# A change to a kernel

A Trainium2 kernel in raw Bass. Each change is traced through the code before it is run; then its result is given, and at the end why.

## The inputs

From the reference program:

~~~python
D_MODEL = 1024
BATCH = 1
SEQ = 512
DEPTH = 2
DEC_BATCH = 8
DEC_SEQ = 4
PAST_LEN = 4096
PAGE_SIZE = 128
D_FF = 2816
ML_HEADS = 4
ML_DK = 128
ML_DV = D_MODEL // ML_HEADS
GLA_HEADS = 4
GLA_DK = 128
GLA_DV = D_MODEL // GLA_HEADS
GLA_RANK = 16
GLA_TAU = 16.0
LRU_WIDTH = D_MODEL
LRU_BLOCKS = 8
LRU_BW = LRU_WIDTH // LRU_BLOCKS
LRU_C = 8.0
CONV_W = 4
CHUNK = 64
N_BRANCH = 3
EPS = 1e-6
ML_QK = ML_HEADS * ML_DK
GLA_QK = GLA_HEADS * GLA_DK
SPLITS = (ML_QK, ML_QK, D_MODEL, D_MODEL, 2 * ML_HEADS, GLA_QK, GLA_QK, D_MODEL, D_MODEL, GLA_RANK, LRU_WIDTH, LRU_WIDTH, N_BRANCH * D_MODEL)
D_IN = ML_QK * 2 + D_MODEL * 2 + 2 * ML_HEADS + GLA_QK * 2 + D_MODEL * 2 + GLA_RANK + LRU_WIDTH * 2 + N_BRANCH * D_MODEL
kernel_name = 'hybrid_mlstm_gla_rglru_macaron_step'
F32 = jnp.float32
~~~

The reference program's inputs, by name, type and shape:

~~~text
x_prompt: float32 [1, 512, 1024]
x_sample: float32 [8, 4, 1024]
state_mlstm_C: float32 [2, 8, 4, 256, 128]
state_mlstm_n: float32 [2, 8, 4, 128]
state_mlstm_m: float32 [2, 8, 4]
state_gla_S: float32 [2, 8, 4, 128, 256]
state_lru_h: float32 [2, 8, 1024]
state_lru_conv: float32 [2, 8, 3, 1024]
norm_ffn1: float32 [2, 1024]
w_ffn1_in: float32 [2, 1024, 5632]
w_ffn1_out: float32 [2, 2816, 1024]
norm_mix: float32 [2, 1024]
w_in: float32 [2, 1024, 11288]
b_ml_if: float32 [2, 8]
g_ml_norm: float32 [2, 1024]
w_gla_lr2: float32 [2, 16, 512]
b_gla_gate: float32 [2, 512]
g_gla_norm: float32 [2, 1024]
w_conv: float32 [2, 4, 1024]
b_conv: float32 [2, 1024]
w_lru_a: float32 [2, 8, 128, 128]
b_lru_a: float32 [2, 1024]
w_lru_i: float32 [2, 8, 128, 128]
b_lru_i: float32 [2, 1024]
lru_lambda: float32 [2, 1024]
w_out: float32 [2, 1024, 1024]
norm_ffn2: float32 [2, 1024]
w_ffn2_in: float32 [2, 1024, 5632]
w_ffn2_out: float32 [2, 2816, 1024]
norm_final: float32 [1024]
~~~

## The kernel

This version passes the check below. Parts that the changes do not touch are left out, as marked.

~~~python
from contextlib import ExitStack
import concourse.bass as bass
from concourse import mybir
F32 = mybir.dt.float32
F32R = mybir.dt.float32r
I32 = mybir.dt.int32
ALU = mybir.AluOpType
ACT = mybir.ActivationFunctionType
ds = bass.ds
P = 128
D = 1024
KT = D // P
DEPTH = 2
T = 512
SEQS, TS = 8, 4
NS = SEQS * TS
N = T + NS
HALF = N // 2
FF = 2816
HEADS = 4
DK = 128
DV = D // HEADS
C = 128
NC = T // C
EPS = 1e-6
NEG = -1e30
LEVELS = [64, 32, 16, 8, 4, 2, 1]
NL = len(LEVELS)
NLS = 2
FF_HALVES = [12, 10]
assert sum(FF_HALVES) * P == FF
W_SLOT = 2048
FFN_BLOCKS = sum(FF_HALVES) + 2 * KT
FFN_TILES = 2 * sum(FF_HALVES) + 2 * KT
HEAD_BLOCKS, HEAD_TILES = 4, 8
LRU_BLOCKS, LRU_TILES = 3, 6
MIX_BLOCKS = 2 * HEADS * HEAD_BLOCKS + KT // 2 * LRU_BLOCKS
GATE_TILES = 2
MIX_TILES = GATE_TILES + 2 * HEADS * HEAD_TILES + KT // 2 * LRU_TILES
OUT_BLOCKS, OUT_TILES = KT // 2, KT
BLK_MIX = FFN_BLOCKS
BLK_OUT = BLK_MIX + MIX_BLOCKS
BLK_FFN2 = BLK_OUT + OUT_BLOCKS
LAYER_BLOCKS = BLK_FFN2 + FFN_BLOCKS
TILE_MIX = FFN_TILES
TILE_OUT = TILE_MIX + MIX_TILES
TILE_FFN2 = TILE_OUT + OUT_TILES
LAYER_TILES = TILE_FFN2 + FFN_TILES
V_MIX, V_FFN2, V_NEXT, V_GML, V_GGLA = 0, 8, 16, 24, 32
V_CONV, V_BCONV, V_BA, V_BI, V_LAM, V_BGLA = 40, 72, 80, 88, 96, 104
V_COLS = 108
V_FIRST = DEPTH * V_COLS
V_ALL = V_FIRST + KT
GATE_W = KT * P
STORES = 2 + HEADS * 3 + HEADS * 2 + 4
def spread(ap, dim, n):
    shape = list(ap.shape)
    shape[dim] = n
    return ap.broadcast_to(shape)
class Chain:
    def __init__(self, eng, sem, ready):
        self.eng, self.sem, self.ready, self.n = eng, sem, ready, 0
        self.spare = eng.alloc_register(f"{sem.name}_spare")
        eng.reg_mov(self.spare, 1)
    def hold(self):
        self.eng.reg_alu(self.spare, self.spare, 1, ALU.max)
    def end(self):
        self.eng.wait_ge(self.ready, self.spare)
    def restart(self):
        self.hold()
        self.eng.sem_clear(self.sem)
        self.n = 0
    def link(self, ins):
        self.n += 1
        ins.then_inc(self.sem, 1)
        self.eng.wait_ge(self.sem, self.n)
CONST_LOADS = 9
def trunk(nc, x_T, w_up1, w_down1, w_mix, w_gates, w_o, w_up2, w_down2, vec, b_if, w_lr2, w_ra, w_ri, consts, level_masks,
          m0, c0, n0, s0, h0, conv0, o_y, o_pc, o_pm, o_ps, o_ph, o_pconv,
          o_sc, o_sn, o_sm, o_ss, o_sh, o_sconv, rows_dram):
    with ExitStack() as ctx:
        def sb(name, shape, dt=F32, where=ctx):
            return where.enter_context(nc.sbuf_tensor(name, shape, dt))
        def sem(name):
            return ctx.enter_context(nc.semaphore(name))
# ... lines 86 to 92 left out
        V = sb("vectors", [P, V_ALL])
        ones = sb("ones", [P, P])
        ident = sb("ident", [P, P])
        eps_t = sb("eps_t", [P, 1])
# ... lines 97 to 106 left out
        nc8 = sb("nc8", [P, DEPTH * KT])
        masks = sb("masks", [P, NL, P], I32)
        neg_p = sb("neg_p", [P, P])
        neg_s = sb("neg_s", [NS, NS])
        seqm = sb("seqm", [NS, SEQS])
        reset = sb("reset", [P, N])
        bif = sb("bif", [HEADS, DEPTH, 2])
        m0t = sb("m0t", [HEADS, DEPTH, SEQS])
        t8 = sb("t8", [P, SEQS])
        m_out = sb("m_out", [HEADS, 1 + SEQS])
        ff = ExitStack()
        hh = sb("hh", [P, FF_HALVES[0], N], F32R, ff)
        hl = sb("hl", [P, FF_HALVES[0], N], F32R, ff)
        gwh, gwl = (t[:, FF_HALVES[1]:FF_HALVES[0], :].rearrange("p t n -> p (t n)")[:, 0:GATE_W] for t in (hh, hl))
        gs = sb("gs", [P, N], where=ff)
        us = sb("us", [P, N], where=ff)
        sg = sb("sg", [P, N], where=ff)
        hp = sb("hp", [P, N], where=ff)
        ff.close()
        merged = sb("merged", [P, KT, N])
        heads = ExitStack()
        qT = sb("qT", [P, N], where=heads)
        kT = sb("kT", [P, N], where=heads)
        qs = sb("qs", [P, N], where=heads)
        val = sb("val", [P, NC + 1, DV + P], where=heads)
        seven = sb("seven", [P, NL, N], where=heads)
        wS = sb("wS", [P, N], where=heads)
        Kw = sb("Kw", [P, NC, P], where=heads)
        Kts = sb("Kts", [NS, P], where=heads)
        Kws = sb("Kws", [NS, SEQS, P], where=heads)
        Cst = sb("Cst", [P, NC, DV + P], where=heads)
        CS = sb("CS", [P, SEQS, DV], where=heads)
        nS = sb("nS", [P, 2, SEQS], where=heads)
        qn = sb("qn", [P, NS], where=heads)
        hsq = sb("hsq", [P, 2, N], where=heads)
        Hh = sb("Hh", [P, 2, N], where=heads)
        Gm = sb("Gm", [P, 2, N], where=heads)
        tg = sb("tg", [P, N], where=heads)
        cols = sb("cols", [P, 8], where=heads)
        lr2 = sb("lr2", [P, P], where=heads)
        heads.close()
        lru = ExitStack()
        mh = sb("mh", [P, KT, N], F32R, lru)
        ml = sb("ml", [P, KT, N], F32R, lru)
        lxp = sb("lxp", [P, 2, T + 3], where=lru)
        lxs = sb("lxs", [P, 2, SEQS, TS + 3], where=lru)
        xc = sb("xc", [P, 2, N], where=lru)
        ii = sb("ii", [P, 2, N], where=lru)
        tt = sb("tt", [P, 2, N], where=lru)
        hseq = sb("hseq", [P, 2, N], where=lru)
        lyg = sb("lyg", [P, 2, N], where=lru)
        wra = sb("wra", [P, KT // 2, P], where=lru)
        wri = sb("wri", [P, KT // 2, P], where=lru)
        h0t = sb("h0t", [P, KT, SEQS], where=lru)
        cv0 = sb("cv0", [P, KT, SEQS, 3], where=lru)
# ... lines 162 to 166 left out
        def psum(name, shape):
            return ctx.enter_context(nc.psum_tensor(name, shape, F32))
        pair = [psum("stream_a", [P, 2, 512]), psum("stream_b", [P, 2, 512])]
        Q = psum("mix", [P, 4, 512])
# ... lines 171 to 176 left out
        tile_free = sem("tile_free")
# ... lines 178 to 194 left out
        state_stored = sem("state_stored")
# ... lines 196 to 200 left out
        a_si, a_exin, a_ex = sem("a_si"), sem("a_exp_in"), sem("a_exp")
        a_scores, a_kw, a_u, a_c = sem("a_scores"), sem("a_weights"), sem("a_update"), sem("a_state")
        a_den, a_out, a_h, a_us = sem("a_denominator"), sem("a_out"), sem("a_h"), sem("a_sample_update")
        a_mean, a_hc, a_sq, a_sqs = sem("a_mean"), sem("a_centred"), sem("a_squares"), sem("a_square_sum")
# ... lines 205 to 218 left out
        RB, SI, EM, Ex = seven[:, 0:4, :], seven[:, 4, :], seven[:, 5, :], seven[:, 6, :]
# ... lines 220 to 222 left out
        def halves(ap):
            return ap.rearrange("p (a b) -> p a b", a=2)
        def banks(p):
            return p[:, :, 0:HALF]
        block = ctx.enter_context(nc.Block())
        @block.sync
        def _(sp):
            sp.dma_start(V[:], vec).then_inc(vec_loaded, 16)
            def load(n, slot, src):
                sp.wait_ge(split_done, n + 1)
                width = src.shape[1]
                sp.dma_start(stage[:, slot, 0:width], src).then_inc(block_loaded[slot], 16)
            def ffn(L, first, w_up, w_down, gates=False):
                n = L * LAYER_BLOCKS + first
                up = down = 0
# ... lines 238 to 266 left out
        def _(pool):
# ... lines 268 to 273 left out
            def split(half_n, through, slot, width):
                pool.wait_ge(block_loaded[slot], half_n * 16 + 16)
                pool.wait_ge(tile_done, through + 2)
                chain.hold()
                w = stage[:, slot, 0:width]
                chain.link(pool.tensor_tensor(wh[:, slot, 0:width], w, spread(zero_t[:], 1, width), ALU.add))
                pool.tensor_tensor(wl[:, slot, 0:width], stage[:, slot, 0:width],
                                   wh[:, slot, 0:width].bitcast(F32), ALU.subtract).then_inc(split_done, 1)
            def run(L, first, blocks, width, first_tile, tiles_each, ahead, before=None):
                half = L * (LAYER_BLOCKS // 2) + first // 2
                t = L * LAYER_TILES + first_tile
                last = t if before is None else L * LAYER_TILES + before
                chain.restart()
                split(half, last - ahead, 0, width)
                split(half, last, 1, width)
                with pool.Fori(1, blocks // 2) as i:
                    chain.restart()
                    for j in range(2):
                        split(half + i, t + (i * 2 + (j - 1)) * tiles_each, j, width)
            def gate_weights(L, free):
                pool.wait_ge(gate_loaded, L * 16 + 16)
                pool.wait_ge(tile_done, L * LAYER_TILES + (free + 2))
                chain.restart()
                chain.link(pool.tensor_tensor(gwh, gstage[:], spread(zero_t[:], 1, GATE_W), ALU.add))
                pool.tensor_tensor(gwl, gstage[:], gwh.bitcast(F32), ALU.subtract).then_inc(gate_split, 1)
            def ffn(L, first, first_tile, ahead, gates=False):
                for half, tiles in enumerate(FF_HALVES):
                    run(L, first, tiles, 2 * D, first_tile, 2, ahead)
                    if gates and half == 1:
                        gate_weights(L, first_tile)
                    run(L, first + tiles, KT, tiles * P, first_tile + 2 * tiles, 1, 2)
                    ahead = 1
                    first += tiles + KT
                    first_tile += 2 * tiles + KT
# ... lines 308 to 315 left out
        def _(pe):
            def three_pass(out, lhs, rhs, first, last):
                (lh, ll), (rh, rl) = lhs, rhs
                for a, b, f, z in ((lh, rh, first, False), (ll, rh, False, False), (lh, rl, False, last)):
                    mm = [pe.matmul(out(h), a(h), b(h), start=f, stop=z) for h in range(2)]
                return mm[-1]
            def block_ready(n):
                pe.wait_ge(split_done, n + 3)
# ... lines 324 to 341 left out
            def norm_squares():
                pe.wait_ge(const_loaded, 16 * CONST_LOADS)
                for h in range(2):
                    mm = pe.matmul(Q[:, h, 0:HALF], ones[:], acc[:, h * HALF:(h + 1) * HALF], start=True, stop=True)
                return mm
            def ffn_in_block(L, n, t, j, norm=None):
                block_ready(n)
                tile(t, 0, KT, 2 * P, 0, weights=(wh[:, j], wl[:, j]), fresh=norm)
                if norm is not None:
                    pe.wait_ge(acc_ready, norm)
                    norm_squares().then_inc(norm_sum, 1)
                tile(t + 1, 1, KT, 2 * P, P, weights=(wh[:, j], wl[:, j]))
            def ffn(L, first, first_tile, h_base, norm):
# ... lines 355 to 357 left out
                for half, tiles in enumerate(FF_HALVES):
# ... lines 359 to 367 left out
                    with pe.Fori(0, KT // 2) as i:
                        for j in range(2):
                            block_ready(i * 2 + (n + j))
                            tile(i * 2 + (t + j), j, tiles, P, 0, act=(hh, hl), weights=(wh[:, j], wl[:, j]),
                                 late=lambda left: pe.wait_ge(h_done, hd - left))
                    n, t = n + KT, t + KT
            def value_tiles(t, j):
                for which, starts in enumerate(([c * C for c in range(NC)], [N - C])):
                    pe.wait_ge(tile_free, t + which + 1)
                    for c, tok in enumerate(starts):
                        out = pair[which][:, c // 2, c % 2 * DV:(c % 2 + 1) * DV]
                        for k in range(KT):
                            for a, b, f, z in ((xh, wh, k == 0, False), (xl, wh, False, False),
                                               (xh, wl, False, k == KT - 1)):
                                mm = pe.matmul(out, a[:, k, tok:tok + C], b[:, j, k * DV:(k + 1) * DV],
                                               start=f, stop=z)
                    mm.then_inc(tile_done, 1)
            def pair_block(n, t, j, after_first=None):
                block_ready(n)
                tile(t, 0, KT, 2 * P, 0, weights=(wh[:, j], wl[:, j]))
                if after_first:
                    after_first()
                tile(t + 1, 1, KT, 2 * P, P, weights=(wh[:, j], wl[:, j]))
            def gate_block(L):
                pe.wait_ge(gate_split, L + 1)
                tile(L * LAYER_TILES + (TILE_MIX + 1), 1, KT, P, 0, weights=(gwh, gwl), count=GATE_TILES,
                     fresh=L * (3 * KT) + 2 * KT)
                pe.wait_ge(acc_ready, L * (3 * KT) + 2 * KT)
                norm_squares()
                for c in range(NC + 1):
                    tok = c * C if c < NC else N - C
                    mm = pe.matmul(Q[:, 2, c:c + 1], acc[:, tok:tok + C], ones[:, 0:1], start=True, stop=True)
                mm.then_inc(norm_sum, 1)
            def sample_states(b_, v, out_col, lhs_of):
                for s_ in range(SEQS):
                    mm = pe.matmul(Q[:, b_, out_col + s_ * TS:out_col + (s_ + 1) * TS], lhs_of(s_, v),
                                   qs[:, T + s_ * TS:T + (s_ + 1) * TS], start=False, stop=s_ == SEQS - 1,
                                   skip_group_check=True)
                return mm
            def sample_updates(pair_, b_, done):
                for e in range(2):
                    mm = pe.matmul(Q[:, b_, e * DV:(e + 1) * DV], Kws[:, 2 * pair_ + e, :], val[0:NS, NC, 0:DV],
                                   start=True, stop=True)
                mm.then_inc(done, 1)
            def column_sum(src, b_, done):
                for h in range(2):
                    mm = pe.matmul(Q[:, b_ + h, 0:HALF], ones[:], src[:, h * HALF:(h + 1) * HALF], start=True, stop=True)
                mm.then_inc(done, 1)
            def mlstm_head(L, i):
                B = L * HEADS + i
# ... lines 418 to 420 left out
                pair_block(n, t, 0)
                block_ready(n + 1)
                value_tiles(t + 2, 1)
                pe.wait_ge(tile_free, t + 4)
                pe.wait_ge(root_done, L * (2 * HEADS) + i + 1)
                pe.wait_ge(head_samples, taken)
                for c in range(NC):
                    sl = slice(c * C, (c + 1) * C)
                    pe.matmul(Q[:, 0, sl], kT[:, sl], qT[:, sl], start=True, stop=True)
                for c in range(NC):
                    sl = slice(c * C, (c + 1) * C)
                    pe.transpose(Q[:, 1, sl], kT[:, sl], ident[:])
                sm = slice(T, N)
                pe.matmul(Q[0:NS, 2, 0:NS], kT[:, sm], qT[:, sm], start=True, stop=True)
                pe.transpose(Q[0:NS, 2, NS:NS + P], kT[:, sm], ident[:])
                pe.wait_ge(a_rows, B * 16 + 16)
                for c in range(NC + 1):
                    m = C if c < NC else NS
                    mm = pe.matmul(Q[0:m, 2, 200 + c:201 + c], RB[0:1, 3, c * C:c * C + m], ones[0:1, 0:1],
                                   start=True, stop=True)
                mm.then_inc(a_scores, 1)
                def updates():
                    pe.wait_ge(a_kw, B + 1)
                    for c in range(NC):
                        pe.matmul(Q[:, c, 0:DV + P], Kw[:, c, :], val[:, c, :], start=True, stop=True).then_inc(a_u, 1)
                pair_block(n + 2, t + 4, 0, updates)
                def over_chunks(v):
                    vs = slice(v * P, (v + 1) * P)
                    for c in range(NC):
                        sl = slice(c * C, (c + 1) * C)
                        mm = pe.matmul(Q[:, v, sl], val[:, c, vs], wS[:, sl], start=True, stop=c == 0)
                        if c:
                            mm = pe.matmul(Q[:, v, sl], Cst[:, c - 1, vs], qs[:, sl], start=False, stop=True)
                    return mm
                pe.wait_ge(a_c, B * NC + NC)
                over_chunks(2)
                pe.wait_ge(a_cs, B * 32 + 32)
                for v in range(3):
                    pe.matmul(Q[:, 3, v * NS:(v + 1) * NS], val[0:NS, NC, v * P:(v + 1) * P], wS[0:NS, sm],
                              start=True, stop=False, skip_group_check=True)
                    if v < 2:
                        sample_states(3, v, v * NS, lambda s_, v_: CS[:, s_, v_ * P:(v_ + 1) * P])
                pe.matmul(Q[:, 3, 2 * NS:3 * NS], ones[:], qn[:], start=False, stop=True, skip_group_check=True)
                pe.matmul(Q[:, 3, 3 * NS:3 * NS + SEQS], Kts[:], Ex[0:NS, T + TS - 1:N:TS],
                          start=True, stop=True).then_inc(a_den, 1)
                over_chunks(0)
                over_chunks(1).then_inc(a_out, 1)
                def mean():
                    pe.wait_ge(a_h, B + 1)
                    column_sum(wS, 0, a_mean)
                    sample_updates(0, 2, a_us)
                    sample_updates(1, 3, a_us)
                pair_block(n + 3, t + 6, 1, mean)
                pe.wait_ge(a_sqs, B + 1)
                column_sum(hsq[:, 0], 0, a_var)
                for e in (2, 3):
                    pe.wait_ge(head_samples, taken + (e - 1))
                    sample_updates(e, e, a_us)
            def gla_head(L, i):
                B = L * HEADS + i
                n = L * LAYER_BLOCKS + i * HEAD_BLOCKS + (BLK_MIX + HEADS * HEAD_BLOCKS)
                t = L * LAYER_TILES + i * HEAD_TILES + (TILE_MIX + GATE_TILES + HEADS * HEAD_TILES)
                pe.wait_ge(b_lr, B * 16 + 16)
                pe.wait_ge(root_done, L * (2 * HEADS) + HEADS + 1 + i)
                for h in range(2):
                    mm = pe.matmul(Q[:, h, 0:HALF], lr2[64:80, :], xg[64:80, h * HALF:(h + 1) * HALF],
                                   start=True, stop=True)
                mm.then_inc(b_z, 1)
                pair_block(n, t, 0)
                block_ready(n + 1)
                value_tiles(t + 2, 1)
                sm = slice(T, N)
                def ring(r):
                    if r >= 4:
                        pe.wait_ge(b_took, B * 10 + (r - 3))
                    return r % 4
                def scores():
                    pe.wait_ge(b_fac, B + 1)
                    for r in range(NL + 1):
                        q = ring(r)
                        for c in range(NC):
                            sl = slice(c * C, (c + 1) * C)
                            lhs, rhs = (kT[:, sl], qT[:, sl]) if r == 0 else (seven[:, r - 1, sl], seven[:, r - 1, sl])
                            mm = pe.matmul(Q[:, q, sl], lhs, rhs, start=True, stop=True)
                        mm.then_inc(b_ring, 1)
                    q = ring(NL + 1)
                    for c in range(NC):
                        sl = slice(c * C, (c + 1) * C)
                        mm = pe.transpose(Q[:, q, sl], kh[:, sl], ident[:])
                    mm.then_inc(b_ring, 1)
                    q = ring(NL + 2)
                    pe.transpose(Q[0:NS, q, P:2 * P], kh[:, sm], ident[:])
                    pe.matmul(Q[0:NS, q, 0:NS], kT[:, sm], qT[:, sm], start=True, stop=True)
                    for e in range(NLS):
                        lv = seven[:, NL - NLS + e, sm]
                        mm = pe.matmul(Q[0:NS, q, (e + 1) * NS:(e + 2) * NS], lv, lv, start=True, stop=True)
                    mm.then_inc(b_ring, 1)
                pair_block(n + 2, t + 4, 0, scores)
                pe.wait_ge(b_took, B * 10 + 10)
                for c in range(NC):
                    pe.matmul(Q[:, c, 0:DV], Kw[:, c, :], val[:, c, 0:DV], start=True, stop=True).then_inc(b_u, 1)
                def outputs():
                    pe.wait_ge(b_c, B * NC + NC)
# ... lines 524 to 550 left out
                def gates(j):
                    if j2 == 0 and j == 0:
                        pe.wait_ge(l_w, L * 64 + i * 32 + 32)
                    pe.wait_ge(l_xc, pr * 2 + (j + 1))
                    pe.wait_ge(l_sig, pr * 2 + (j + 1))
                    for w_, b_ in ((wra, 0), (wri, 2)):
                        for h in range(2):
                            mm = pe.matmul(Q[:, b_ + h, 0:HALF], w_[:, 2 * j2 + j, :], xc[:, j, h * HALF:(h + 1) * HALF],
                                           start=True, stop=True)
                    mm.then_inc(l_ri, 1)
# ... lines 561 to 565 left out
            with pe.Fori(0, DEPTH) as L:
# ... lines 567 to 575 left out
                with pe.Fori(0, OUT_BLOCKS // 2) as i:
                    for j in range(2):
# ... lines 578 to 580 left out
                        for ks in (range(KT - 2), range(KT - 2, KT)) if j == 0 else (range(KT),):
                            for e in range(2):
                                tile(t + e, e, KT, 2 * P, e * P, act=(mh, ml), weights=(wh[:, j], wl[:, j]), ks=ks,
                                     late=lambda left: pe.wait_ge(m_ready, L * KT + (KT - left)))
                ffn(L, BLK_FFN2, TILE_FFN2, sum(FF_HALVES), L * (3 * KT) + 3 * KT)
            pe.wait_ge(acc_ready, DEPTH * 3 * KT + KT)
            norm_squares().then_inc(norm_sum, 1)
        @block.scalar
        def _(act):
# ... lines 590 to 604 left out
            def ln_1p_exp_neg_abs(dst, src, done):
                chain.link(act.activation(dst, src, ACT.Abs))
                chain.link(act.activation(dst, dst, ACT.Exp, scale=-1.0))
                act.activation(dst, dst, ACT.Ln, bias=one_t[0:dst.shape[0], :]).then_inc(done, 1)
            def high_part(m, g_col):
                act.activation(xh[:, m, :], x[:, m, :], ACT.Copy, scale=V[:, ds(g_col, 1)]).then_inc(xh_ready, 1)
# ... lines 611 to 618 left out
            for l in range(DEPTH):
                ln_1p_exp_neg_abs(c8[:, l * KT:(l + 1) * KT],
                                  V[:, l * V_COLS + V_LAM:l * V_COLS + V_LAM + KT], c8_in)
            def norm_root(k, tokens_too=False):
                act.wait_ge(norm_sum, k + 1)
                if tokens_too:
                    act.activation(sdT[:], Q[:, 2, 0:NC + 1], ACT.Sqrt, bias=eps_t[:], scale=1.0 / D)
                act.activation(halves(sd[:]), banks(Q[:, 0:2]), ACT.Sqrt, bias=eps_t[:],
                               scale=1.0 / D).then_inc(sd_ready, 1)
            def tile_taken(t):
                act.wait_ge(tile_free, t + 3)
            def squares(t, m, g_col):
                tile_taken(t)
                high_part(m, g_col)
                act.activation(sq[:], x[:, m, :], ACT.Square).then_inc(sq_ready, 1)
# ... lines 634 to 647 left out
            def gate_tiles(t):
                for v in range(2):
                    tile_taken(t + v)
                    act.activation(Gm[:, v, :], tg[:], ACT.Sigmoid).then_inc(gate_act, 1)
                for v in range(2):
                    yield
                    tile_taken(t + 2 + v)
                    act.activation(tg[:], tg[:], ACT.Sigmoid).then_inc(gate_act, 1)
            def head_root():
                act.activation(halves(hsq[:, 1, :]), banks(Q[:, 0:2]), ACT.Sqrt, bias=eps_t[:],
                               scale=1.0 / DV).then_inc(root_done, 1)
            def mlstm_head(L, i):
                B = L * HEADS + i
                t = L * LAYER_TILES + i * HEAD_TILES + (TILE_MIX + GATE_TILES)
                stored = L * (16 * STORES) + i * 48 + 32
                act.dma_start(RB.rearrange("p a b -> p (a b)"),
                              spread(rows_dram[ds(i, 1), :], 0, P)).then_inc(a_rows, 16)
                act.wait_ge(a_rows, B * 16 + 16)
                act.activation(SI, RB[:, 1, :], ACT.Exp)
                act.activation(EM, RB[:, 2, :], ACT.Exp).then_inc(a_si, 1)
                act.wait_ge(state_stored, stored)
                act.dma_start(CS[:], c0[L, i]).then_inc(a_cs, 16)
                act.dma_start(nS[:, 0, :], n0[L, i]).then_inc(a_cs, 16)
                act.wait_ge(a_exin, B + 1)
                for c in range(NC):
                    sl = slice(c * C, (c + 1) * C)
                    act.activation(Ex[:, sl], Ex[:, sl], ACT.Exp, bias=cols[:, c:c + 1])
                act.activation(Ex[0:NS, T:N], Ex[0:NS, T:N], ACT.Exp, bias=cols[0:NS, NC:NC + 1]).then_inc(a_ex, 1)
                gates = gate_tiles(t + 4)
                next(gates)
                act.wait_ge(a_c, B * NC + NC)
                act.dma_start(o_pc[L, i], Cst[:, NC - 1, 0:DV + 1]).then_inc(state_stored, 16)
                next(gates)
                act.wait_ge(a_hc, B + 1)
                act.activation(hsq[:], Hh[:], ACT.Square).then_inc(a_sq, 1)
                next(gates, None)
                act.wait_ge(a_var, B + 1)
                head_root()
                act.wait_ge(head_samples, L * (8 * HEADS) + i * 4 + 5)
                act.dma_start(o_sc[L, i], CS[:]).then_inc(state_stored, 16)
                act.dma_start(o_sn[L, i], nS[:, 1, :]).then_inc(state_stored, 16)
            def gla_head(L, i, last=False):
                B = L * HEADS + i
# ... lines 691 to 707 left out
                act.wait_ge(b_c, B * NC + NC)
                act.dma_start(o_ps[L, i], Cst[:, NC - 1, 0:DV]).then_inc(state_stored, 16)
                next(gates)
                act.wait_ge(b_h, B + 1)
# ... lines 712 to 733 left out
                def gelu(v):
                    tile_taken(t + 2 + v)
                    act.activation(lyg[:, v, :], lyg[:, v, :], ACT.Gelu_apprx_tanh).then_inc(l_act, 1)
# ... lines 737 to 780 left out
        def _(dve):
# ... lines 782 to 785 left out
            def tile_ready(t):
                dve.wait_ge(tile_done, t + 3)
            def take(t, slot, dst, scale=None):
                tile_ready(t)
                if scale is None:
                    ins = tt_(halves(dst), banks(pair[slot]), rs2, ALU.mult)
                else:
                    ins = stt(halves(dst), banks(pair[slot]), scale, rs2, ALU.mult, ALU.mult)
                ins.then_inc(tile_free, 1)
                dve.wait_ge(tile_free, t + 3)
            def prepare(m, g_col, n_sq):
                dve.wait_ge(xh_ready, n_sq + 1)
                stt(xl[:, m, :], x[:, m, :], V[:, ds(g_col, 1)], xh[:, m, :].bitcast(F32), ALU.mult, ALU.subtract)
                dve.wait_ge(sq_ready, n_sq + 1)
                tt_(acc[:], acc[:], sq[:], ALU.add).then_inc(acc_ready, 1)
                dve.wait_ge(acc_ready, n_sq + 1)
            def residual(t, slot, m, scale):
                tile_ready(t)
                stt(halves(x[:, m, :]), banks(pair[slot]), scale, halves(x[:, m, :]),
                    ALU.mult, ALU.add).then_inc(tile_free, 1)
                dve.wait_ge(tile_free, t + 3)
            def clear_acc():
                chain.restart()
                link(dve.memset(acc[:], 0.0))
            def reciprocal_norm(k):
                dve.wait_ge(sd_ready, k + 1)
                chain.restart()
                link(dve.reciprocal(rstd[:], sd[:]))
# ... lines 814 to 862 left out
            def gate_rows(L):
                R = [merged[0:HEADS, r, :] for r in range(KT)]
                tile_ready(L * LAYER_TILES + (TILE_MIX + 1))
                g = banks(pair[1])
                link(tt_(halves(R[4]), g[0:HEADS], rs2[0:HEADS], ALU.mult))
                link(tt_(halves(R[5]), g[32:32 + HEADS], rs2[32:32 + HEADS], ALU.mult))
                tt_(halves(glr), g[64:80], rs2[64:80], ALU.mult).then_inc(tile_free, 1)
                link(ts_(R[4], R[4], bif[:, ds(L, 1), 0], None, ALU.add))
                ts_(R[5], R[5], bif[:, ds(L, 1), 1], None, ALU.add).then_inc(gate_in, 1)
                dve.wait_ge(gate_ln, L + 1)
                link(stt(R[7], R[5], 0.0, R[6], ALU.min, ALU.subtract))
                link(dve.tensor_tensor_scan(R[5], reset[0:HEADS, :], R[7], 0.0, ALU.mult, ALU.add))
                link(tt_(R[3], R[4], R[5], ALU.subtract))
                take(L * LAYER_TILES + (TILE_MIX + GATE_TILES), 0, qT[:])
                m0_ = m0t[:, ds(L, 1), :].rearrange("p a s -> p (a s)")
                link(tt_(t8[0:HEADS, :], R[7][:, T:N:TS], m0_, ALU.add))
                link(dve.tensor_copy(R[6], R[7]))
                link(dve.memset(R[6][:, T:N:TS], NEG))
                link(dve.tensor_copy(R[0], R[4]))
                link(tt_(R[0][:, T:N:TS], R[4][:, T:N:TS], t8[0:HEADS, :], ALU.max))
                link(dve.tensor_tensor_scan(R[7], R[6], R[0], 0.0, ALU.add, ALU.max))
                link(ts_(R[2], R[7], -1.0, None, ALU.mult))
                link(tt_(R[0], R[5], R[7], ALU.subtract))
                link(dve.tensor_copy(R[1][:, 0:C], R[0][:, 0:C]))
                for c in range(1, NC):
                    link(ts_(R[1][:, c * C:(c + 1) * C], R[0][:, c * C:(c + 1) * C], R[7][:, c * C - 1:c * C],
                             None, ALU.add))
                sv = [r[:, T:N].rearrange("p (s t) -> p s t", t=TS) for r in R]
                link(tt_(sv[1], sv[0], spread(m0_.unsqueeze(2), 2, TS), ALU.add))
                link(dve.tensor_copy(m_out[:, 0:1], R[7][:, T - 1:T]))
                dve.tensor_copy(m_out[:, 1:], R[7][:, T + TS - 1:N:TS]).then_inc(rows_ready, 1)
                take(L * LAYER_TILES + (TILE_MIX + GATE_TILES + 1), 1, kT[:], DK ** -0.5)
            def take_values(t):
                take_prompt_values(t)
                take_sample_values(t + 1)
            def take_prompt_values(t):
                tile_ready(t)
                tt_(val[:, 0:NC, 0:DV], pair[0][:].rearrange("p a (b v) -> p (a b) v", b=2),
                    spread(rstdT[:, 0:NC].unsqueeze(2), 2, DV), ALU.mult).then_inc(tile_free, 1)
                dve.wait_ge(tile_free, t + 3)
            def take_sample_values(t):
                tile_ready(t)
                ts_(val[0:NS, NC, 0:DV], pair[1][C - NS:C, 0, 0:DV], rstdT[C - NS:C, NC:NC + 1], None,
                    ALU.mult).then_inc(tile_free, 1)
                dve.wait_ge(tile_free, t + 3)
            def take_gate(L, i, t, slot, v, acts, kind, g_col, between=None):
                take(t, slot, tg[:])
                if between:
                    between()
                dve.wait_ge(gate_act, acts + 1)
                if kind == "silu":
                    link(tt_(Gm[:, v, :], Gm[:, v, :], tg[:], ALU.mult))
                if kind == "branch":
                    link(stt(Gm[:, v, :], Gm[:, v, :], V[:, ds(g_col, 1)], tg[:], ALU.mult, ALU.mult))
            def states(c_, width, dec, b_of, up, done, base):
                dve.wait_ge(up, base + (c_ + 1))
                src = Q[:, b_of(c_), 0:width]
                if c_ == 0:
                    ins = dve.tensor_copy(Cst[:, 0, 0:width], src)
                else:
                    ins = stt(Cst[:, c_, 0:width], Cst[:, c_ - 1, 0:width], dec(c_), src, ALU.mult, ALU.add)
                ins.then_inc(done, 1)
                dve.wait_ge(done, base + (c_ + 1))
            def sample_states(decay, pair_, b_, updated, B, number):
                dve.wait_ge(updated, B * 4 + (pair_ + 1))
                for e in range(2):
                    s_ = 2 * pair_ + e
                    k = T + s_ * TS + TS - 1
                    ins = stt(CS[:, s_, :], CS[:, s_, :], decay[:, k:k + 1], Q[:, b_, e * DV:(e + 1) * DV],
                              ALU.mult, ALU.add)
                ins.then_inc(head_samples, 1)
                dve.wait_ge(head_samples, number * 4 + (pair_ + 2))
            def square_sum(squared, k, done):
                dve.wait_ge(squared, k + 1)
                tt_(hsq[:, 0, :], hsq[:, 0, :], hsq[:, 1, :], ALU.add).then_inc(done, 1)
                dve.wait_ge(done, k + 1)
            def merge_head(i, first, number, done=None):
                dve.wait_ge(root_done, number + 2)
                link(dve.reciprocal(hsq[:, 1, :], hsq[:, 1, :]))
                r = spread(hsq[:, 1, :].unsqueeze(1), 1, 2)
                mo_ = merged[:, ds(i * 2, 2), :]
                if first:
                    link(tt_(mo_, Hh[:], r, ALU.mult))
                else:
                    link(tt_(Hh[:], Hh[:], r, ALU.mult))
                    ins = tt_(mo_, mo_, Hh[:], ALU.add)
                    if done is None:
                        link(ins)
                    else:
                        ins.then_inc(done, 1)
            def mlstm_head(L, i, first=False):
                B = L * HEADS + i
# ... lines 955 to 964 left out
                dve.wait_ge(a_si, B + 1)
                link(tt_(qs[:], qT[:], SI, ALU.mult))
                if not first:
                    take_values(t + 2)
                link(tt_(Ex[:, 0:T].rearrange("p (c t) -> p c t", c=NC),
                         RB[:, 0, 0:T].rearrange("p (c t) -> p c t", c=NC),
                         spread(neg_p[:].unsqueeze(1), 1, NC), ALU.add))
                link(tt_(Ex[0:NS, T:N], RB[0:NS, 0, T:N], neg_s[:], ALU.add))
                dve.wait_ge(a_scores, B + 1)
                link(dve.tensor_copy(cols[0:NS, NC:NC + 1], Q[0:NS, 2, 200 + NC:201 + NC]))
                dve.tensor_copy(cols[:, 0:NC], Q[:, 2, 200:200 + NC]).then_inc(a_exin, 1)
                dve.wait_ge(a_ex, B + 1)
                exv = Ex[:, 0:T].rearrange("p (c t) -> p c t", c=NC)
                link(tt_(wS[:, 0:T], Ex[:, 0:T], Q[:, 0, :], ALU.mult))
                link(tt_(wS[0:NS, T:N], Ex[0:NS, T:N], Q[0:NS, 2, 0:NS], ALU.mult))
                link(tt_(Kw[:], Q[:, 1, :].rearrange("p (c t) -> p c t", c=NC),
                         spread(exv[:, :, C - 1:C], 2, P), ALU.mult))
                link(dve.tensor_copy(Kts[:], Q[0:NS, 2, NS:NS + P]))
                tt_(Kws[:], spread(Kts[:].unsqueeze(1), 1, SEQS),
                    spread(Ex[0:NS, T + TS - 1:N:TS].unsqueeze(2), 2, P), ALU.mult).then_inc(a_kw, 1)
                dve.wait_ge(a_cs, B * 32 + 32)
                link(tt_(qn[:].rearrange("p (s t) -> p s t", t=TS), qs[:, T:N].rearrange("p (s t) -> p s t", t=TS),
                         spread(nS[:, 0, :].unsqueeze(2), 2, TS), ALU.mult))
                take_gate(L, i, t + 4, 0, 0, acts, "sigmoid", None)
                for c in range(NC):
                    states(c, DV + P, lambda c: SI[:, c * C + C - 1:(c + 1) * C], lambda c: c, a_u, a_c, B * NC)
                if not first:
                    merge_head(i - 1, True, number - 1)
                take_gate(L, i, t + 5, 1, 1, acts + 1, "sigmoid", None)
                dve.wait_ge(a_den, B + 1)
                for sl, den in ((slice(0, T), Q[:, 2, :]), (slice(T, N), Q[:, 3, 2 * NS:3 * NS])):
                    link(stt(tg[:, sl], den, -1.0, EM[:, sl], ALU.mult, ALU.max))
                    link(tt_(tg[:, sl], tg[:, sl], den, ALU.max))
                link(dve.reciprocal(tg[:], tg[:]))
                link(tt_(nS[:, 1, :], nS[:, 0, :], SI[:, T + TS - 1:N:TS], ALU.mult))
                link(tt_(Hh[:, :, T:N], Q[:, 3, 0:2 * NS].rearrange("p (v t) -> p v t", v=2),
                         spread(tg[:, T:N].unsqueeze(1), 1, 2), ALU.mult))
                link(tt_(nS[:, 1, :], nS[:, 1, :], Q[:, 3, 3 * NS:3 * NS + SEQS], ALU.add))
                dve.wait_ge(a_out, B + 1)
                link(tt_(Hh[:, :, 0:T], Q[:, 0:2, :], spread(tg[:, 0:T].unsqueeze(1), 1, 2), ALU.mult))
                tt_(wS[:], Hh[:, 0, :], Hh[:, 1, :], ALU.add).then_inc(a_h, 1)
                take_gate(L, i, t + 6, 0, 0, acts + 2, "branch", gcol)
                dve.wait_ge(a_mean, B + 1)
                for v in range(2):
                    ins = stt(halves(Hh[:, v, :]), banks(Q[:, 0:2]), -1.0 / DV, halves(Hh[:, v, :]), ALU.mult, ALU.add)
                ins.then_inc(a_hc, 1)
                sample_states(SI, 0, 2, a_us, B, number)
                sample_states(SI, 1, 3, a_us, B, number)
                square_sum(a_sq, B, a_sqs)
                take_gate(L, i, t + 7, 1, 1, acts + 3, "branch", gcol + 1)
                link(tt_(Hh[:], Hh[:], Gm[:], ALU.mult))
                sample_states(SI, 2, 2, a_us, B, number)
                sample_states(SI, 3, 3, a_us, B, number)
            def gla_head(L, i, first=False):
                B = L * HEADS + i
# ... lines 1020 to 1032 left out
                for l in range(NL):
                    h_ = LEVELS[l]
                    m_ = N if l >= NL - NLS else T
                    bv = bc[:, 0:m_].rearrange("p (n a h) -> p n a h", a=2, h=h_)
                    ev = seven[:, l, 0:m_].rearrange("p (n a h) -> p n a h", a=2, h=h_)
                    mid = spread(bv[:, :, 0, h_ - 1:h_], 2, h_)
                    tt_(ev[:, :, 1, :], bv[:, :, 1, :], mid, ALU.subtract)
                    ins = tt_(ev[:, :, 0, :], mid, bv[:, :, 0, :], ALU.subtract)
                link(ins)
                bp = bc[:, 0:T].rearrange("p (c t) -> p c t", c=NC)
                bs = bc[:, T:N].rearrange("p (c t) -> p c t", c=SEQS)
                tt_(kh[:, 0:T].rearrange("p (c t) -> p c t", c=NC), spread(bp[:, :, C - 1:C], 2, C), bp, ALU.subtract)
                tt_(kh[:, T:N].rearrange("p (c t) -> p c t", c=SEQS), spread(bs[:, :, TS - 1:TS], 2, TS), bs,
                    ALU.subtract).then_inc(b_diff, 1)
                take(t + 1, 1, kT[:])
                dve.wait_ge(b_exp, B + 1)
                for l in range(NL):
                    if l == NL // 2:
                        take_prompt_values(t + 2)
                    h_ = LEVELS[l]
                    m_ = N if l >= NL - NLS else T
                    ev = seven[:, l, 0:m_].rearrange("p (n a h) -> p n a h", a=2, h=h_)
                    for a, src in ((1, qT), (0, kT)):
# ... lines 1056 to 1062 left out
                def ring(r):
                    dve.wait_ge(b_ring, B * 10 + (r + 1))
                def level(r):
                    ring(r)
                    av = wS[:, 0:T].rearrange("p (c t) -> p c t", c=NC)
                    src = Q[:, r % 4, :].rearrange("p (c t) -> p c t", c=NC)
                    if r == 0:
                        ins = tt_(av, src, spread(ident[:].unsqueeze(1), 1, NC), ALU.mult)
                    else:
                        chain.hold()
                        ins = dve.copy_predicated(av, spread(masks[:, r - 1, :].unsqueeze(1), 1, NC), src)
                    ins.then_inc(b_took, 1)
                    dve.wait_ge(b_took, B * 10 + (r + 1))
                for r in range(NL + 1):
                    level(r)
                ring(8)
                dve.tensor_copy(Kw[:], Q[:, 0, :].rearrange("p (c t) -> p c t", c=NC)).then_inc(b_took, 1)
                ring(9)
                As = wS[0:NS, T:N]
# ... lines 1082 to 1084 left out
                tt_(Kws[:], spread(Q[0:NS, 1, P:2 * P].unsqueeze(1), 1, SEQS),
                    spread(seqm[:].unsqueeze(2), 2, P), ALU.mult).then_inc(b_took, 1)
                take_gate(L, i, t + 5, 1, 1, acts + 1, "silu", None)
                for c in range(NC):
# ... lines 1089 to 1105 left out
                def at(j):
                    return i * 4 + (2 * j2 + j)
                def take_x(j):
                    tile_ready(t + j)
                    tt_(lxp[:, j, 3:3 + HALF], pair[j][:, 0, 0:HALF], rstd[:, 0:HALF], ALU.mult)
                    tt_(lxp[:, j, 3 + HALF:3 + T], pair[j][:, 1, 0:T - HALF], rstd[:, HALF:T], ALU.mult)
                    tt_(lxs[:, j, :, 3:3 + TS],
                        pair[j][:, 1, T - HALF:HALF].rearrange("p (s t) -> p s t", t=TS),
                        rstd[:, T:N].rearrange("p (s t) -> p s t", t=TS), ALU.mult).then_inc(tile_free, 1)
                    dve.wait_ge(tile_free, t + (j + 3))
                    dve.wait_ge(l_vec, L * 32 + 32)
                    link(dve.tensor_copy(lxs[:, j, :, 0:3], cv0[:, at(j), :, :]))
# ... lines 1118 to 1148 left out
                def take_y(v):
                    take(t + 2 + v, v, lyg[:, v, :])
# ... lines 1151 to 1155 left out
                recur(0)
                take_y(1)
                take(t + 4, 0, tt[:, 0])
                recur(1)
                take(t + 5, 1, tt[:, 1])
                for v in range(2):
                    dve.wait_ge(l_act, pr * 4 + (3 + v))
                    link(tt_(tt[:, v], tt[:, v], lyg[:, v, :], ALU.mult))
                    link(tt_(tt[:, v], tt[:, v], hseq[:, v, :], ALU.mult))
                    link(tt_(tt[:, v], tt[:, v], merged[:, at(v), :], ALU.add))
                    link(dve.tensor_copy(mh[:, at(v), :], tt[:, v]))
                    tt_(ml[:, at(v), :], tt[:, v], mh[:, at(v), :].bitcast(F32), ALU.subtract).then_inc(m_ready, 1)
                    dve.wait_ge(m_ready, pr * 2 + (v + 1))
                dve.memset(t8[:], 0.0).then_inc(lru_done, 1)
                dve.wait_ge(lru_done, pr + 2)
            with dve.Fori(0, DEPTH) as L:
                ffn(L, 0, 0, L * 3, L * V_COLS + V_MIX)
                dve.memset(t8[:], 0.0).then_inc(tile_free, 1)
                dve.wait_ge(tile_free, L * LAYER_TILES + (TILE_MIX + 3))
                reciprocal_norm(L * 3 + 1)
                link(dve.reciprocal(rstdT[:], sdT[:]))
                gate_rows(L)
                dve.wait_ge(rows_ready, L + 1)
                chain.restart()
                link(dve.memset(val[:, :, DV:DV + P], 1.0))
                mlstm_head(L, 0, first=True)
                chain.hold()
                with dve.Fori(1, HEADS) as i:
                    mlstm_head(L, i)
                gla_head(L, 0, first=True)
                chain.hold()
                with dve.Fori(1, HEADS) as i:
                    gla_head(L, i)
                chain.restart()
                merge_head(HEADS - 1, False, L * (2 * HEADS) + (2 * HEADS - 1), heads_done)
                dve.wait_ge(heads_done, L + 1)
                link(dve.memset(lxp[:, :, 0:3], 0.0))
                with dve.Fori(0, KT // 4) as i:
                    lru_pair(L, i, 0)
                    lru_pair(L, i, 1)
                clear_acc()
                with dve.Fori(0, KT // 2) as i:
                    chain.restart()
                    for j in range(2):
                        residual(L * LAYER_TILES + i * 2 + (TILE_OUT + j), j, i * 2 + j, 1.0)
                        prepare(i * 2 + j, L * V_COLS + i * 2 + (V_FFN2 + j), L * (3 * KT) + i * 2 + (2 * KT + j))
                dve.wait_ge(state_stored, L * (16 * STORES) + 16 * STORES)
                ffn(L, TILE_FFN2, sum(FF_HALVES), L * 3 + 2, L * V_COLS + V_NEXT)
            reciprocal_norm(3 * DEPTH)
# ... lines 1205 to 1208 left out
def _layout(inputs):
# ... lines 1210 to 1215 left out
    def up(w):
        w = w.reshape(DEPTH, KT, P, 2, FF // P, P)
        return w.transpose(0, 4, 2, 1, 3, 5).reshape(DEPTH, FF // P, P, 2 * D)
    def down(w):
        w = w.reshape(DEPTH, FF // P, P, KT, P).transpose(0, 3, 2, 1, 4)
        b = np.zeros((DEPTH, 2 * KT, P, FF_HALVES[0] * P), f)
        first = 0
        for h, n in enumerate(FF_HALVES):
            b[:, h * KT:(h + 1) * KT, :, 0:n * P] = w[:, :, :, first:first + n].reshape(DEPTH, KT, P, n * P)
            first += n
        return b
    def blocks(w):
        n = w.shape[2] // (2 * P)
        return w.reshape(DEPTH, KT, P, n, 2 * P).transpose(0, 3, 2, 1, 4).reshape(DEPTH, n, P, 2 * D)
# ... lines 1230 to 1235 left out
    for q, k, v, o, br in ((mq, mk, mv, mo, 0), (gq, gk, gv, gg, 1)):
        for h in range(HEADS):
            c1, c2 = slice(h * DK, (h + 1) * DK), slice(h * DV, (h + 1) * DV)
            order += [q[..., c1], k[..., c1], v[..., c2], o[..., c2], mg[..., br * D + h * DV:br * D + (h + 1) * DV]]
    for j in range(KT // 2):
        c2 = slice(j * 2 * P, (j + 1) * 2 * P)
# ... lines 1242 to 1247 left out
    def feat(v):
        return v.reshape(DEPTH, -1, P).transpose(0, 2, 1)
# ... lines 1250 to 1279 left out
_OUTS = {
# ... lines 1281 to 1285 left out
def kernel(**inputs):
# ... lines 1287 to 1292 left out
    for name, v in _layout(inputs).items():
        arrays[f"in_{name}"] = v
        args[name] = nc.dram_tensor(f"in_{name}", v.shape, mb.dt.from_np(v.dtype), kind="ExternalInput").ap()
    for name, shape in _OUTS.items():
        args[name] = nc.dram_tensor(f"out_{name}", shape, mb.dt.float32, kind="ExternalOutput").ap()
    args["rows_dram"] = nc.dram_tensor("rows_scratch", (HEADS, 4 * N), mb.dt.float32, kind="Internal").ap()
# ... lines 1299 to 1314 left out
~~~

## The check

Each version is built for the chip and then run in the instruction-level simulator with its race detector on. The run must end, and the outputs must be finite and agree with the reference within bounds. A version can fail by a data race, a semaphore race, a deadlock, NaN or inf, wrong values, a read of memory that it has not written, or a refusal by the build. The simulator fills memory that was never written with NaN and refuses most reads of bytes that still belong to an earlier tile.

## Change 1, to the kernel above

~~~diff
--- before.py
+++ after.py
@@ -128,13 +128,14 @@
         qT = sb("qT", [P, N], where=heads)
         kT = sb("kT", [P, N], where=heads)
         qs = sb("qs", [P, N], where=heads)
-        val = sb("val", [P, NC + 1, DV + P], where=heads)
+        val = sb("val", [P, NC + 1, DV + 1], where=heads)
         seven = sb("seven", [P, NL, N], where=heads)
         wS = sb("wS", [P, N], where=heads)
         Kw = sb("Kw", [P, NC, P], where=heads)
+        sb("unused", [P, (2 * NC + 1) * (P - 1)], where=heads)
         Kts = sb("Kts", [NS, P], where=heads)
         Kws = sb("Kws", [NS, SEQS, P], where=heads)
-        Cst = sb("Cst", [P, NC, DV + P], where=heads)
+        Cst = sb("Cst", [P, NC, DV + 1], where=heads)
         CS = sb("CS", [P, SEQS, DV], where=heads)
         nS = sb("nS", [P, 2, SEQS], where=heads)
         qn = sb("qn", [P, NS], where=heads)
@@ -442,21 +443,24 @@
                 def updates():
                     pe.wait_ge(a_kw, B + 1)
                     for c in range(NC):
-                        pe.matmul(Q[:, c, 0:DV + P], Kw[:, c, :], val[:, c, :], start=True, stop=True).then_inc(a_u, 1)
+                        pe.matmul(Q[:, c, 0:DV + 1], Kw[:, c, :], val[:, c, :], start=True, stop=True).then_inc(a_u, 1)
                 pair_block(n + 2, t + 4, 0, updates)
                 def over_chunks(v):
                     vs = slice(v * P, (v + 1) * P)
                     for c in range(NC):
                         sl = slice(c * C, (c + 1) * C)
-                        mm = pe.matmul(Q[:, v, sl], val[:, c, vs], wS[:, sl], start=True, stop=c == 0)
+                        here = val[:, c, vs] if v < 2 else ones[:]
+                        mm = pe.matmul(Q[:, v, sl], here, wS[:, sl], start=True, stop=c == 0)
                         if c:
-                            mm = pe.matmul(Q[:, v, sl], Cst[:, c - 1, vs], qs[:, sl], start=False, stop=True)
+                            before = Cst[:, c - 1, vs] if v < 2 else spread(Cst[:, c - 1, DV:DV + 1], 1, P)
+                            mm = pe.matmul(Q[:, v, sl], before, qs[:, sl], start=False, stop=True)
                     return mm
                 pe.wait_ge(a_c, B * NC + NC)
                 over_chunks(2)
                 pe.wait_ge(a_cs, B * 32 + 32)
                 for v in range(3):
-                    pe.matmul(Q[:, 3, v * NS:(v + 1) * NS], val[0:NS, NC, v * P:(v + 1) * P], wS[0:NS, sm],
+                    here = val[0:NS, NC, v * P:(v + 1) * P] if v < 2 else ones[0:NS, :]
+                    pe.matmul(Q[:, 3, v * NS:(v + 1) * NS], here, wS[0:NS, sm],
                               start=True, stop=False, skip_group_check=True)
                     if v < 2:
                         sample_states(3, v, v * NS, lambda s_, v_: CS[:, s_, v_ * P:(v_ + 1) * P])
@@ -987,7 +991,7 @@
                          spread(nS[:, 0, :].unsqueeze(2), 2, TS), ALU.mult))
                 take_gate(L, i, t + 4, 0, 0, acts, "sigmoid", None)
                 for c in range(NC):
-                    states(c, DV + P, lambda c: SI[:, c * C + C - 1:(c + 1) * C], lambda c: c, a_u, a_c, B * NC)
+                    states(c, DV + 1, lambda c: SI[:, c * C + C - 1:(c + 1) * C], lambda c: c, a_u, a_c, B * NC)
                 if not first:
                     merge_head(i - 1, True, number - 1)
                 take_gate(L, i, t + 5, 1, 1, acts + 1, "sigmoid", None)
@@ -1177,7 +1181,7 @@
                 gate_rows(L)
                 dve.wait_ge(rows_ready, L + 1)
                 chain.restart()
-                link(dve.memset(val[:, :, DV:DV + P], 1.0))
+                link(dve.memset(val[:, :, DV:DV + 1], 1.0))
                 mlstm_head(L, 0, first=True)
                 chain.hold()
                 with dve.Fori(1, HEADS) as i:
~~~

### Trace

1. The diff, hunk by hunk.
- Allocation: `val` goes from [P, 5, 384] to [P, 5, 257] and `Cst` from [P, 4, 384] to [P, 4, 257]. A new `unused` [P, 9 * 127] sits between `Kw` and `Kts`.
- PE `updates`: the output is `Q[:, c, 0:257]`, the moving operand `val[:, c, :]`.
- PE `over_chunks`: for v = 2 the stationary operands become `ones[:]` and a broadcast of `Cst[:, c - 1, 256:257]`.
- PE sample loop: for v = 2 the stationary operand becomes `ones[0:NS, :]`.
- DVE `states`: width 257.
- DVE memset: `val[:, :, 256:257]`.
- No semaphore, increment or wait is altered.

2. Space and addresses, in bytes per partition from the `ff` base.
- `merged` takes 8 * 544 * 4 = 17408. `qT`, `kT` and `qs` end at 23936.
- Before: `val` ..31616, `seven` ..46848, `wS` ..49024, `Kw` ..51072, `Kts` ..51584, `Kws` ..55680, `Cst` ..61824.
- After: `val` ..29076, `seven` ..44308, `wS` ..46484, `Kw` ..48532, `unused` ..53104, `Kts` ..53616, `Kws` ..57712, `Cst` 57712 + 4112 = 61824.
- `CS` and all that follows keep their places. If the allocator rounds to 32 bytes, the three odd sizes add 12, 4 and 16 bytes, 32 in all; growth is negligible.

3. Do the moved buffers land on bytes still in use from the FFN region?
- `gwh` covers 21760..25856, `gwl` 47872..51968. `gwl` used to lie under `wS`, `Kw` and `Kts`; now it lies under `Kw` and `unused`.
- `gate_block` reads both on PE, and its `tile_done` is awaited by `gate_rows` through `tile_ready(L * LAYER_TILES + (TILE_MIX + 1))`. The memset of `val` follows `dve.wait_ge(rows_ready, L + 1)`, and `Kw` is first written after `dve.wait_ge(a_ex, B + 1)`. Both are later than the gate reads.
- `seven` now starts at 29076, deeper in `hl` (26112..52224). The `RB` DMA reads scratch rows derived from `gate_rows`. Its issue wait on ACT is not printed, but the tensors it meets (`hl`) are the same ones as at the old address.
- `Kws` now reaches 57712 and so meets `gs`, `us` and `sg`. Its writer on DVE is behind `a_ex`, which ACT raises after its earlier FFN work; the FFN bodies are left out, but the gate tiles are computed from the finished residual.

4. Do they collide with the LRU overlay?
- `mh` 17408..34816, `ml` ..52224, `lxp` ..56344, `lxs` ..56792, `xc` ..61144, `ii` ..65496.
- `Kws` now meets `lxs` and `xc` as well as `lxp`. Its PE reads are the sample updates; DVE consumes those updates through `dve.wait_ge(updated, B * 4 + (pair_ + 1))` before `merge_head` and `heads_done`. The printed LRU writes to `lxp` and `lxs` are DVE writes after `dve.wait_ge(heads_done, L + 1)`.
- The last chunk of `Cst`, read by the DMA to `o_ps`, moves from 60288..61312 to 60796..61820. Either range meets `xc` and `ii`, no new tensor. The exact guard before those LRU writes lies in lines left out; nothing printed shows it to depend on the 508-byte shift.
- The LRU weights and `h0t`, `cv0` stay over the same late buffers, since those did not move.

5. Who writes the column that remains in `val`?
- `link(dve.memset(val[:, :, DV:DV + 1], 1.0))` writes column 256 of all five chunks once per layer. `take_prompt_values` and `take_sample_values` write only 0:DV, so for heads 0, 1 and 3 alike column 256 stays 1.0.
- The next layer's `gwh` may overwrite chunk 0 and part of chunk 1; the memset is repeated inside the `L` loop.
- PE reads `val[:, c, :]` after `pe.wait_ge(a_kw, B + 1)`, and `link(...)` awaited the memset well before DVE raised `a_kw`. That read has full coverage: 256 value columns plus one.

6. The update and the state recurrence with width 257.
- Output of c = 0: 257 fp32 = 1028 bytes, inside one 2048-byte bank; likewise banks 1, 2 and 3. Stationary `Kw[:, c, :]` is 128 by 128, moving 257 columns, below 512. The operands are F32, not F32R, and start at multiples of 4 since 1028 is one, satisfying the element alignment stated by the Trainium skill (SBUF).
- An odd count raises no half-word matter, because every element is a full word.
- DVE c = 0 copies `Q[:, 0, 0:257]` to `Cst[:, 0, 0:257]`; c = 3 combines `Cst[:, 2, 0:257]` with bank 3. Neither reads PSUM column 257 or above, so leftovers there do not enter. `dve.wait_ge(done, base + (c_ + 1))` orders each link of the recurrence.
- The store uses `Cst[:, NC - 1, 0:DV + 1]`, exactly 257 columns, all written.

7. Is the denominator of the prompt equal to the old one?
- Formerly columns 256..383 of `val` were all 1.0, so `ones[:]` is the same 128 by 128 matrix. `norm_squares` with scale `1.0 / D`, and `column_sum` with `-1.0 / DV`, treat `ones` as all 1.
- `ones` is a constant; PE awaited `const_loaded` in `norm_squares` before any head.
- Formerly columns 256..383 of `Cst` each held the same n vector, as each came from Kw.T times a column of ones under the same decay. The broadcast of column 256 repeats that vector 128 times. Shape: `Cst[:, c - 1, 256:257]` is [P, 1], `spread(..., 1, P)` makes [P, P].
- Trips: c = 0 uses `ones` alone with stop true; c = 1 adds chunk 0; c = 3 adds chunk 2. `pe.wait_ge(a_c, B * NC + NC)` means that all four states are complete before the read.

8. Is a zero-step stationary operand legal?
- Partitions come from dim 0, stepping one row; the later dim has step 0, count 128. The Trainium skill (SBUF) gives an operand as a start address and step/count pairs, with later dims stepping within the partition. Zero needs no wide field and stays inside `Cst`.
- Fast weight load is off for fp32, so its chunk scheme is not involved. The product contracts over 128 partitions on both sides. No printed constraint rejects it, though the builder's full checks are not printed; this carries a small residual risk.

9. The sample part.
- v = 2 formerly read `val[0:NS, NC, 256:384]`, 32 rows of ones; `ones[0:NS, :]` is [32, 128], matching `wS[0:NS, sm]` with 32 rows.
- The group at bank 3 columns 64..95 opens with start true and is continued by `ones[:]` against `qn[:]`. Groups v = 0 and v = 1 have finished their additions before v = 2 clears the bits, and the order of issue on PE is unaltered. The Trainium skill (PSUM) says that matmul writes land in issue order and a start clears bits, not data.

10. Remaining readers.
- GLA updates read `val[:, c, 0:DV]` and write only `Q[:, c, 0:DV]`; its store reads 0:DV of `Cst`. Both fit 257.
- `outputs` and parts of `gla_head` are left out. GLA has no denominator column in any printed line.
- `unused` has no reader or writer, so it raises no unwritten read.

11. Forecast. No fault was found. The riskiest new access is the broadcast of `Cst[:, c - 1, DV:DV + 1]` as a stationary operand; its data are closed by `pe.wait_ge(a_c, B * NC + NC)` and the width-257 `states`, its form by the in-row step rule. The address shifts stay behind `rows_ready`, `a_ex` and `heads_done` as far as printed. A pass is expected.

Verdict before the run: it passes the check (chance of passing: 88 in 100).

### Result

The version passed the check. It also gave the right result on a Trainium2 chip.

## Why change 1 passed

A near version failed with a data race:

~~~text
RaceCondition: Single-core race (core 0)
WRITE(lxs) without proper synchronization with prior op READ(Cst) that updates state_stored to 336, but this WRITE only waited on state_stored >= 320. The prior op is SDMA packets on HWDGE queue of Activation (qActDynamicHW) engines 0,1,2,3,4,5,6,7,8,9,10,11,12,13,14,15 (#52 on engine 0).
[cut]
~~~

From that version to this one:

~~~diff
--- before.py
+++ after.py
@@ -133,4 +133,5 @@
         wS = sb("wS", [P, N], where=heads)
         Kw = sb("Kw", [P, NC, P], where=heads)
+        sb("unused", [P, (2 * NC + 1) * (P - 1)], where=heads)
         Kts = sb("Kts", [NS, P], where=heads)
         Kws = sb("Kws", [NS, SEQS, P], where=heads)
~~~

From the first byte of `merged`, the padding keeps the last `Cst` chunk clear of `lxp` and `lxs`. Counting the sizes alone here and below, without any rounding to 32 bytes, `Cst` starts at 17408 + 6528 + 5140 + 15232 + 2176 + 2048 + 4572 + 512 + 4096 = 57712. The `o_ps` store reads its chunk 3 at 60796 to 61820, over `xc` (56792 to 61144) and `ii`; before the change it was 60288 to 61312, over the same two.

Without `sb("unused", ...)`, `Cst` starts at 53140 and that read covers 56224 to 57248, which includes all of `lxs` (56344 to 56792). `take_x` writes `lxs` before `dve.wait_ge(l_vec, L * 32 + 32)`.

The message fits: the first layer's count reaches 32 + 4 * 48 = 224 after the mLSTM heads and 320 after three GLA heads, so 336 is likely the last head's `o_ps` store. DVE had only 320 behind it. `heads_done` orders compute, not that store.

`xc` and `ii` are written in left-out lines, likely behind the `l_vec` wait; the clean pass shows that their writes are ordered.

The rule comes from the message and the DMA skill page: a compute write over a DMA's source must be ordered behind that DMA, for example by a wait for its full completion count. The narrowed columns themselves stay equivalent: `ones`, and a broadcast of column 256, replace identical columns.

The trace in hindsight. The forecast was right. Step 4 decided it: it found the `o_ps` read over `xc` and `ii` in both layouts. Its claim that the guard does not depend on the shift rested on left-out lines, and it did not say that `lxs` lacks that guard.

Step 3 is false in "deeper in `hl`": `seven` moved from 5504 to 2964 bytes past the start of `hl`. Its "used to lie under `wS`, `Kw` and `Kts`" omits `Kws`, which then held 51584 to 55680 while `gwl` ended at 51968.

The result settles step 8's doubt about the broadcast stationary operand, in the build and on the chip, and step 3's unprinted waits in the simulator.

To carry over. When shrinking a tensor moves later ones in a hand-overlaid region, recompute which next-phase tensor each outstanding DMA source lies under, and check that the first write there follows a wait for that DMA's full count.
